# A change to a kernel

A Trainium2 kernel in Tile. Each change is traced through the code before it is run; then its result is given, and at the end why.

## The inputs

From the reference program:

~~~python
D_MODEL = 1024
BATCH = 1
SEQ = 512
DEPTH = 1
HEAD_DIM = 64
N_HEADS_A = 8
N_KV_A = 2
GQA_GROUP = N_HEADS_A // N_KV_A
N_HEADS_B = 8
WIDTH_A = N_HEADS_A * HEAD_DIM
WIDTH_B = N_HEADS_B * HEAD_DIM
KV_WIDTH_A = N_KV_A * HEAD_DIM
IN_WIDTH = WIDTH_A + 2 * KV_WIDTH_A + 3 * WIDTH_B
D_FF = 2816
CONV_WIDTH = 3
GRID_W = 64
ROPE_THETA = 10000.0
ROPE_AXIS_DIM = HEAD_DIM // 2
Q_BLOCK = 128
DIL_BLOCK = 64
DILATED_PATTERNS = ((128, 1), (512, 4), (2048, 16))
NORM_EPS = 1e-6
NEG_INF = -1e30
CTX_LEN = 256
EPS = 1e-6
MIX_WIDTH = D_MODEL
SSD_INNER = MIX_WIDTH // 2
SSD_HEAD_DIM = 64
SSD_HEADS = SSD_INNER // SSD_HEAD_DIM
SSD_GROUPS = 2
SSD_HEADS_PER_GROUP = SSD_HEADS // SSD_GROUPS
SSD_STATE = 128
CONV_WIDTH_2 = 5
CONV_DIM = SSD_INNER + 2 * SSD_GROUPS * SSD_STATE
CHUNK = 128
DT_MIN = 0.001
DT_MAX = 0.1
ATTN_WIDTH = MIX_WIDTH - SSD_INNER
ATTN_Q_HEADS = ATTN_WIDTH // HEAD_DIM
ATTN_KV_HEADS = 2
Q_PER_KV = ATTN_Q_HEADS // ATTN_KV_HEADS
WINDOW = 128
TOP_K = 2
def setup_inputs(seed=0):
    out = dict(first_inputs(seed))
    for name, value in second_inputs(seed + 1).items():
        if name != "x":
            out[name + "_2"] = value
    return out
def setup_inputs(seed=0):
    import zlib
    import numpy as np
    out = dict(_drawn_inputs(seed))
    spreads = {}
    factors = {'conv_b': 4.175,
     'ctx_2': 4.016,
     'b_ada_2': 3.927,
     'norm1_2': 8.0,
     'conv_b_2': 8.0,
     'd_skip_2': 200.0,
     'ssd_norm_2': 8.0,
     'attn_sinks_2': 8.0,
     'norm2_2': 7.364,
     'b_group_2': 8.0,
     'b_expert_2': 8.0,
     'norm_final_2': 23.6}
    for name, (base, spread) in spreads.items():
        noise = np.random.default_rng([zlib.crc32(name.encode()), seed]).standard_normal(out[name].shape)
        drawn = base * np.exp(spread * noise) if base else spread * noise
        out[name] = jnp.asarray(drawn.astype(out[name].dtype))
    for name, factor in factors.items():
        out[name] = (out[name] * factor).astype(out[name].dtype)
    return out
~~~

## The kernel

This version passes the check below. Parts that the changes do not touch are left out, as marked.

~~~python
from contextlib import ExitStack
import numpy as np
import concourse.bass as bass
import concourse.tile as tile
from concourse import mybir
from concourse.bass import ds
# ... lines 7 to 12 stand in the diff
PSUM = bass.MemoryType.PSUM
P = 128
T = 512
D = 1024
NT = T // P
# ... lines 18 to 21 left out
NCTX = 256
# ... lines 23 to 25 left out
NEG = -1e30
def _tables():
# ... lines 28 to 47 left out
    mask2 = np.where(dist <= 128, 0.0, NEG)
    iota256 = np.broadcast_to(np.arange(256)[None], (P, 256))
    slot = np.arange(16)[None] * P + p
    parts = {
        "ident": (p == j), "triF": (p <= j), "triB": (p >= j), "triS": (p < j), "triG": (p > j),
        "ones": np.ones((P, P)), "ca": tok(ca), "sa": tok(sa), "cb": tok(cb), "sb": tok(sb),
        "mask2": mask2, "iota256": iota256, "slot": slot,
# ... lines 55 to 58 left out
    off, at = {}, 0
# ... lines 60 to 65 left out
    bias = []
# ... lines 67 to 78 left out
    off, at = {}, 0
# ... lines 80 to 84 left out
_ROFF, _NR = _offsets(_ROW)
def _layout(i):
# ... lines 87 to 90 left out
    r = {"x": a["x"][0], "ctx": a["ctx_2"][0], "const": _CONST, "bias": _BIAS}
# ... lines 92 to 99 left out
    z, xbc, dt, q, k, v = np.split(w, np.cumsum([512, 1024, 16, 512, 128]), axis=1)
# ... lines 101 to 117 left out
    r["vec"] = np.concatenate([vec[n] for n, _ in _VEC], 1)
    b = a["b_ada_2"][0]
    row = {"qag": a["qa_norm_g"][_PERM], "kag": a["ka_norm_g"][_PERM], "dtb": a["dt_bias_2"].reshape(-1),
           "alog": a["a_log_2"].reshape(-1), "dskip": a["d_skip_2"].reshape(-1), "sink": a["attn_sinks_2"].reshape(-1),
           "rb": np.concatenate([a["b_group_2"][0], a["b_expert_2"][0]]),
# ... lines 123 to 128 stand in the diff
        self.dbg = dbg or {}
        self.n = 0
    def dump(self, name, ap):
        if name in self.dbg:
            self.nc.gpsimd.dma_start(self.dbg[name], ap)
    def name(self, s):
        self.n += 1
# ... lines 136 to 143 stand in the diff
    def v(self, name, i=None, n=1):
        o, w = _VOFF[name]
        return self.vec[:, o:o + w] if i is None else self.vec[:, o + i:o + i + n]
    def open_wp(self, es, wbufs, hbufs, **kw):
        self.wbufs, self.hbufs = wbufs, hbufs
        self.wp = self.pool(es, self.name("wp"), **kw)
    def evac(self, i):
        return False
    def wsplit(self, src, n):
        nc = self.nc
        raw = self.wp.tile([P, 1088], F32, tag="wraw", bufs=self.wbufs, name=self.name("wraw"))
        nc.sync.dma_start(raw[:, :n], src)
        h = self.wp.tile([P, 1088], F32R, tag="wh", bufs=self.hbufs, name=self.name("wh"))
        l = self.wp.tile([P, 1088], F32R, tag="wl", bufs=self.hbufs, name=self.name("wl"))
        nc.scalar.activation(h[:, :n], raw[:, :n], AF.Copy)
        nc.vector.tensor_tensor(l[:, :n], raw[:, :n], h[:, :n], ALU.subtract)
        return h, l
    def wraw(self, src, n):
        raw = self.wp.tile([P, 1088], F32, tag="wraw", bufs=self.wbufs, name=self.name("wraw"))
        self.nc.sync.dma_start(raw[:, :n], src)
        return raw
    def mm3(self, ps, lh, ll, rh, rl, first, last):
        mm = self.nc.tensor.matmul
        mm(ps, lh, rh, start=first, stop=False, skip_group_check=True)
        mm(ps, lh, rl, start=False, stop=False, skip_group_check=True)
        mm(ps, ll, rh, start=False, stop=last, skip_group_check=True)
    def rstd(self, ss, scale, n, pool):
        nc = self.nc
        v = pool.tile([P, 16], F32, tag="rs_v", bufs=3, name=self.name("rsv"))
        nc.vector.tensor_scalar(v[:, :n], ss, scale, EPS, op0=ALU.mult, op1=ALU.add)
# ... lines 174 to 176 left out
    def rownorm(self, xt, pool, junk):
        nc = self.nc
        ss = pool.tile([P, 16], F32, tag="rs_s", bufs=6, name=self.name("rss"))
        nc.scalar.activation(junk, xt, AF.Square, accum_out=ss[:, :1])
        return self.rstd(ss[:, :1], 1.0 / D, 1, pool)
    def rope(self, out, xin, cos, sin, nt, nh, pool):
# ... lines 183 to 186 left out
        for t in range(nt):
# ... lines 188 to 191 left out
            nc.vector.tensor_tensor(a1, xi, cos[:, t, None, :].to_broadcast([P, nh, 64]), ALU.mult)
            nc.gpsimd.tensor_tensor(a2[:, :, :32], xi[:, :, 32:], sin[:, t, None, :32].to_broadcast([P, nh, 32]), ALU.mult)
            nc.gpsimd.tensor_tensor(a2[:, :, 32:], xi[:, :, :32], sin[:, t, None, 32:].to_broadcast([P, nh, 32]), ALU.mult)
            nc.vector.tensor_tensor(out[:, t], a1, a2, ALU.add)
    def headnorm(self, out, psv, nt, nh, pool):
# ... lines 197 to 202 left out
        nc.vector.reduce_sum(out=ss[:, :g], in_=sq[:, :g * 64].rearrange("p (g d) -> p g d", d=64), axis=AX.X)
        r = self.rstd(ss[:, :g], 1.0 / 64, g, pool)
        for t in range(nt):
            nc.vector.tensor_tensor(out[:, t], psv[:, t], r[:, t * nh:(t + 1) * nh, None].to_broadcast([P, nh, 64]), ALU.mult)
    def transT(self, tok, c0, nt=NT, tag="tp"):
        ps = self.ps(tag)
        for t in range(nt):
            self.nc.tensor.transpose(ps[:, t * P:(t + 1) * P], tok[:, t, c0:c0 + P], self.c("ident"))
        return ps
    def stack(self, st, ps, e, n, scale):
        nc = self.nc
        src = ps[64 * e:64 * e + 64, :n]
        if isinstance(scale, float):
            nc.scalar.activation(st[0:64, :n], src, AF.Copy, scale=scale)
            s2 = scale
        else:
            nc.scalar.activation(st[0:64, :n], src, AF.Copy, scale=scale[64 * e:64 * e + 64])
            s2 = scale[0:64]
        nc.vector.scalar_tensor_tensor(st[64:128, :n], src, s2, st[0:64, :n], op0=ALU.mult, op1=ALU.subtract)
    def swap(self, st2, st, n):
        self.nc.gpsimd.tensor_copy(st2[0:64, :n], st[64:128, :n])
        self.nc.gpsimd.tensor_copy(st2[64:128, :n], st[0:64, :n])
# ... lines 225 to 231 stand in the diff
        nconst = _CONST.shape[1]
        self.const = cp.tile([P, nconst], F32, name="const")
        self.vec = cp.tile([P, _NV], F32, name="vec")
        self.row = cp.tile([P, _NR - 3 * D], F32, name="row")
        self.mhalf = cp.tile([P, 16], F32, name="mhalf")
# ... lines 237 to 240 left out
        self.qbg8 = cp.tile([P, 1], F32, name="qbg8")
    def setup2(self, pool):
# ... lines 243 to 246 left out
        nc.scalar.dma_start(self.row, A["row"][:, :_NR - 3 * D].to_broadcast([P, _NR - 3 * D]))
        for i, g in ((0, "qag"), (2, "kag")):
            o, _ = _ROFF[g]
# ... lines 250 to 252 left out
            nc.vector.tensor_tensor(self.tabs[:, i], ca, gr[:, None, :].to_broadcast([P, NT, 64]), ALU.mult)
            nc.vector.tensor_tensor(self.tabs[:, i + 1, :, :32], sa[:, :, :32], gr[:, None, 32:].to_broadcast([P, NT, 32]), ALU.mult)
            nc.vector.tensor_tensor(self.tabs[:, i + 1, :, 32:], sa[:, :, 32:], gr[:, None, :32].to_broadcast([P, NT, 32]), ALU.mult)
        nc.vector.tensor_scalar(self.tabs[:, 0:2], self.tabs[:, 0:2], 0.125, None, op0=ALU.mult)
        nc.vector.tensor_scalar(self.qbg8, self.v("qbg"), 0.125, None, op0=ALU.mult)
    def norm_transpose(self, src, nt, tp, H, L, scale, bias=None, F=None):
        nc = self.nc
        xn = []
        for t in range(nt):
# ... lines 262 to 264 left out
            xn.append(xh)
        w = nt * P
        for k in range(NK):
            ps = self.ps("tp")
            for t in range(nt):
                nc.tensor.transpose(ps[:, t * P:(t + 1) * P], xn[t][:, k * P:(k + 1) * P], self.c("ident"))
            if F is not None:
                nc.scalar.activation(F[:, k, :w], ps[:, :w], AF.Identity, scale=scale(k), bias=bias(k))
            elif bias is None:
                nc.scalar.activation(H[:, k, :w], ps[:, :w], AF.Copy, scale=scale(k))
                nc.vector.scalar_tensor_tensor(L[:, k, :w], ps[:, :w], scale(k), H[:, k, :w], op0=ALU.mult, op1=ALU.subtract)
# ... lines 276 to 295 left out
    def softmax(self, S_ps, pool, bias=None):
        nc = self.nc
        nm = pool.tile([P, 4], F32, tag="nm", bufs=4, name=self.name("nm"))
        pt = pool.tile([P, 512], F32, tag="pt", bufs=3, name=self.name("pt"))
# ... lines 300 to 306 left out
        nc.scalar.activation(pt, src, AF.Exp, bias=nm[:, 0:1], accum_out=nm[:, 2:3])
# ... lines 308 to 311 left out
        ps = self.ps("tp")
        for k in range(4):
            self.nc.tensor.transpose(ps[:, k * P:(k + 1) * P], pt[:, k * P:(k + 1) * P], self.c("ident"))
# ... lines 315 to 318 left out
    def attention(self, pool, getq, getk, getv, mH, mL, gain, bias=None):
# ... lines 320 to 323 left out
        for pr in range(4):
            qs, ks, bt = nxt
            o = self.ps("o")
            for qt in range(NT):
                if qt == 1 and pr < 3:
                    nxt = prep(pr + 1)
                PTs = []
                for e in range(2):
                    S = self.ps("s")
                    nc.tensor.matmul(S, qs[e][:, qt * P:(qt + 1) * P], ks[e][0], start=True, stop=False)
                    nc.tensor.matmul(S, qs[e][:, qt * P:(qt + 1) * P], ks[e][1], start=False, stop=True)
                    pt = self.softmax(S, pool, bt[e][:, 384 - P * qt:896 - P * qt] if bias else None)
                    PT = pool.tile([P, 512], F32, tag="PT", bufs=5, name=self.name("PT"))
# ... lines 337 to 366 left out
    def block1_attention(self, es):
# ... lines 368 to 373 left out
        with ExitStack() as e1:
# ... lines 375 to 389 left out
            st = self.pool(es, "st1")
# ... lines 391 to 422 left out
            kS = []
# ... lines 424 to 435 left out
                        a = st.tile([P, 512], F32R, tag="qs", bufs=4, name=self.name("qs"))
# ... lines 437 to 456 left out
        def bias(h):
            b = st.tile([P, 896], F32, tag="bias", bufs=4, name=self.name("bias"))
# ... lines 459 to 473 left out
    def ffn(self, es):
# ... lines 475 to 482 left out
        tp = self.pool(es, "fft")
        for lo, hi in ((0, 6), (6, 12), (12, 17), (17, 22)):
            gH, gL = [], []
            for i in range(lo, hi):
                uu = []
                for g in range(2):
# ... lines 489 to 497 left out
                    nc.scalar.activation(u, ps, AF.Identity, scale=cw[1], bias=self.v("cb", ch))
# ... lines 499 to 502 left out
                    uu.append(u)
# ... lines 504 to 506 left out
                nc.scalar.activation(h, uu[0], AF.Copy)
                nc.gpsimd.tensor_tensor(l, uu[0], h, op=ALU.subtract)
                gH.append(h)
                gL.append(l)
            nk = hi - lo
            for c in range(2):
                pss = [self.ps(g) for g in ("s", "s", "tp", "tp")]
                for k0 in range(0, nk, 2):
                    m = min(2, nk - k0)
                    wh, wl = [x[:, :m * 512].rearrange("p (k n) -> p k n", k=m) for x in self.wsplit(A["wd"][c][:, lo + k0:lo + k0 + m, :], m * 512)]
                    for t in range(NT):
                        for k in range(m):
                            kk = k0 + k
                            self.mm3(pss[t], gH[kk][:, t * P:(t + 1) * P], gL[kk][:, t * P:(t + 1) * P], wh[:, k, :], wl[:, k, :], kk == 0, kk == nk - 1)
# ... lines 521 to 524 left out
    def open2(self, es, es2):
        cp = self.cp2 = self.pool(es, "cp2", side="right")
        self.modT = cp.tile([P, 48, 2], F32, name="modT")
        self.g1b = cp.tile([P, D], F32, name="g1b")
        self.g2b = cp.tile([P, D], F32, name="g2b")
        self.aff = [cp.tile([P, 8], F32, name=f"aff{i}") for i in range(3)]
# ... lines 531 to 536 stand in the diff
        self.v2 = kv.tile([P, 6, P], F32, name="v2")
    def open_ctx(self, es):
        self.ap = self.pool(es, "adap", side="right")
        self.cA = self.pool(es, "ctxA", side="right")
        self.ces = es
# ... lines 542 to 545 left out
    def ada(self):
        nc, A, tp = self.nc, self.A, self.ap
        for t, n in ((self.g1b, "bg1"), (self.g2b, "bg2")):
            o, w = _ROFF[n]
            nc.scalar.dma_start(t, A["row"][:, o:o + w].to_broadcast([P, w]))
        nc.vector.tensor_scalar(self.cwh[:, :40], self.v("cw2"), 0.5, None, op0=ALU.mult)
# ... lines 552 to 557 stand in the diff
        nc.vector.scalar_tensor_tensor(sc, th, 1.0, self.v("cc"), op0=ALU.add, op1=ALU.mult)
        nc.vector.tensor_scalar(sc, sc, 0.5, None, op0=ALU.mult)
        s3 = sc.rearrange("p (k c) -> p k c", c=2)
        for r in range(3):
# ... lines 562 to 570 left out
            for j in range(4):
                nc.scalar.activation(mr[32 * j:32 * j + 2, :], ps[32 * j:32 * j + 2, :], AF.Copy)
            pt = self.ps("o")
            for b in range(4):
                nc.tensor.transpose(pt[:, b * P:(b + 1) * P], mr[:, b * P:(b + 1) * P], self.c("ident"))
            m = self.modT[:, r * 16:(r + 1) * 16, :]
            nc.vector.tensor_copy(m.rearrange("p (j b) c -> p b j c", j=4), pt.rearrange("p (b j q) -> p b j q", b=4, q=32)[:, :, :, :2])
            nc.vector.tensor_tensor(m, m, self.v("bada")[:, r * 16:(r + 1) * 16, None].to_broadcast([P, 16, 2]), ALU.add)
            if r > 0:
                g, j0 = (self.g1b, 0) if r == 1 else (self.g2b, 2)
                for j in range(2):
                    pb = self.ps("o")
                    q = 32 * (j0 + j)
                    nc.tensor.matmul(pb, self.c("ident")[:, q:q + 1].to_broadcast([P, P]), mr, start=True, stop=True)
                    o = g[:, j * 512:(j + 1) * 512]
                    nc.vector.tensor_tensor(o, pb, o, ALU.add)
            for i, (rr, blk, col, g) in enumerate(((0, 8, 0, "n1"), (0, 8, 1, "n1"), (2, 32, 0, "n2"))):
                if rr == r:
                    nc.vector.scalar_tensor_tensor(self.aff[i], self.modT[:, blk:blk + 8, col], 1.0, self.v(g), op0=ALU.add, op1=ALU.mult)
# ... lines 590 to 592 left out
    def rw(self, name):
        o, w = _ROFF[name]
        return self.row[:, o:o + w]
    def conv5(self, out, ps, ct, n, pool):
# ... lines 597 to 600 left out
        nc.scalar.activation(t[:, :n], ps, AF.Identity, scale=w(2), bias=self.cwh[:, 40 + ct:41 + ct])
# ... lines 602 to 609 left out
        k = [pool.tile([P, 64], F32, tag=f"sp{i}", bufs=1, name=self.name("sp"))[:, :n] for i in range(4)]
        e, s, s2, p = k
        nc.vector.scalar_tensor_tensor(e, z, -1.0, z, op0=ALU.mult, op1=ALU.max)
        nc.scalar.activation(e, e, AF.Exp, scale=-1.0)
# ... lines 614 to 623 left out
    def tok_layout(self, xsT, BT, xs_tok, B_tok, nch, tag="tp"):
# ... lines 625 to 628 left out
                nc.tensor.transpose(ps[:, i * P:(i + 1) * P], xsT[i][:, c * P:(c + 1) * P], self.c("ident"))
# ... lines 630 to 634 left out
                    nc.tensor.transpose(ps[:, (2 * c + g) * P:(2 * c + g + 1) * P], BT[:, g, (c0 + c) * P:(c0 + c + 1) * P], self.c("ident"))
            nc.vector.tensor_copy(B_tok[:, c0:c0 + 2, :].rearrange("p c n -> p (c n)"), ps)
    def decays(self, dt, nch, cp, tp, tag="tp"):
        nc = self.nc
        n = nch * 8
        nc.vector.tensor_tensor(dt, dt, self.rw("dtb")[:, None, :].to_broadcast([P, nch, 16]), ALU.add)
        self.softplus(dt.rearrange("p c h -> p (c h)"), nch * 16, tp)
        mk = lambda s: cp.tile([P, 2, nch, 8], F32, name=self.name(s))
        a, acs, eacs, etot, dec = mk("a"), mk("acs"), mk("eacs"), mk("etot"), mk("dec")
        eA = self.expA.rearrange("p (d h) -> p d h", d=2)
        dt4 = dt.rearrange("p c (d h) -> p d c h", d=2)
        for d in range(2):
            nc.vector.scalar_tensor_tensor(a[:, d], dt4[:, d], -1.0, eA[:, d, None, :].to_broadcast([P, nch, 8]), op0=ALU.mult, op1=ALU.mult)
        ps = self.ps(tag)
        af = a.rearrange("p d c h -> p d (c h)")
        nc.tensor.matmul(ps[:, 0:n], self.c("triF"), af[:, 0], start=True, stop=True)
        nc.tensor.matmul(ps[:, n:2 * n], self.c("triB"), af[:, 1], start=True, stop=True)
        nc.tensor.matmul(ps[:, 2 * n:4 * n], self.c("ones"), a.rearrange("p d c h -> p (d c h)"), start=True, stop=True)
        nc.tensor.matmul(ps[:, 4 * n:5 * n], self.c("triG"), af[:, 0], start=True, stop=True)
        nc.tensor.matmul(ps[:, 5 * n:6 * n], self.c("triS"), af[:, 1], start=True, stop=True)
        fl = lambda x: x.rearrange("p d c h -> p (d c h)")
        nc.vector.tensor_copy(fl(acs), ps[:, :2 * n])
        nc.scalar.activation(fl(eacs), fl(acs), AF.Exp)
        nc.scalar.activation(fl(etot), ps[:, 2 * n:4 * n], AF.Exp)
        nc.scalar.activation(fl(dec), ps[:, 4 * n:6 * n], AF.Exp)
        for d in range(2):
            nc.vector.tensor_tensor(dec[:, d], dec[:, d], dt4[:, d], ALU.mult)
        return a, acs, eacs, etot, dec
    def state(self, xs_tok, B_tok, dec, d, c, tp, tag="s"):
# ... lines 664 to 667 left out
        ps = self.ps(tag)
# ... lines 669 to 676 left out
    def context(self):
        nc, A, tp = self.nc, self.A, self.cA
        xsT = [tp.tile([P, NCTX], F32, name=f"cxs{i}") for i in range(4)]
        BT = tp.tile([P, 2, NCTX], F32, name="cBT")
        dt = tp.tile([P, 2, 16], F32, name="cdt")
        kt = tp.tile([P, 2, P], F32, name="ckt")
        with ExitStack() as e1:
# ... lines 684 to 701 left out
                            nc.tensor.transpose(ps[:, (2 * j + t) * P:(2 * j + t + 1) * P], xc[:, t, (k0 + j) * P:(k0 + j + 1) * P], self.c("ident"))
# ... lines 703 to 705 left out
            with ExitStack() as e2:
                t2 = self.pool(e2, "ctxv", side="right")
                for c in range(3):
                    ps = self.ps("o")
                    for half in range(2):
                        w = self.craw(A["w2"][c][:, 4 * half:4 * half + 4, :], 1024)[:, :1024].rearrange("p (k n) -> p k n", k=4)
                        for i in range(2):
                            for k in range(4):
                                kk = 4 * half + k
                                nc.tensor.matmul(ps[:, i * NCTX:(i + 1) * NCTX], w[:, k, i * P:(i + 1) * P], hcT[:, kk, :],
                                                 start=kk == 0 and i == 0, stop=kk == NK - 1, skip_group_check=True)
                    for i in range(2):
                        ct = 2 * c + i
                        self.conv5(xsT[ct] if ct < 4 else BT[:, ct - 4, :], ps[:, i * NCTX:(i + 1) * NCTX], ct, NCTX, t2)
                ws = [self.craw(A["w2k"][:, 4 * half:4 * half + 4, :], 1088).rearrange("p (k n) -> p k n", k=4) for half in range(2)]
                for t in range(2):
# ... lines 722 to 724 left out
                    nc.scalar.activation(kt[:, t, :], ps[:, :P], AF.Copy)
                    nc.scalar.activation(self.v2[:, 4 + t, :], ps[:, P:2 * P], AF.Copy)
                    nc.vector.tensor_copy(dt[:, t, :], ps[:, 2 * P:272])
        self.kstack2(self.transT(kt, 0, 2, "o"), 512, 256)
        with ExitStack() as e1:
            tp = self.pool(e1, "ctxC", side="right")
            xs_tok = tp.tile([P, 2, 512], F32, name="cxst")
            B_tok = tp.tile([P, 2, 256], F32, name="cBt")
            self.tok_layout(xsT, BT, xs_tok, B_tok, 2, "o")
            a, acs, eacs, etot, dec = self.decays(dt, 2, tp, tp, "o")
            for d, order in ((0, (0, 1)), (1, (1, 0))):
                h = self.h0[d]
                ps = self.state(xs_tok, B_tok, dec, d, order[0], tp, "o")
                nc.scalar.activation(h, ps, AF.Copy)
                ps = self.state(xs_tok, B_tok, dec, d, order[1], tp, "o")
                self.advance(h, h, etot, d, order[1], ps)
        for d in range(2):
            self.dump(f"h0{d}", self.h0[d])
    def kstack2(self, ps, o, n):
        nc = self.nc
        for e in range(2):
            a, b = self.kS[e]
            src = ps[64 * e:64 * e + 64, :n]
            nc.scalar.activation(a[0:64, o:o + n], src, AF.Copy)
            nc.vector.tensor_tensor(a[64:128, o:o + n], src, a[0:64, o:o + n], ALU.subtract)
            nc.gpsimd.tensor_copy(b[0:64, o:o + n], a[64:128, o:o + n])
            nc.gpsimd.tensor_copy(b[64:128, o:o + n], a[0:64, o:o + n])
    def block2_mix(self):
        nc, A = self.nc, self.A
# ... lines 754 to 760 stand in the diff
        qtok = sp.tile([P, NT, 512], F32, name="q2")
        dt = sp.tile([P, NT, 16], F32, name="dt2")
        with ExitStack() as e1:
            hp = self.pool(e1, "hx")
            hH = hp.tile([P, NK, T], F32R, name="hxH")
            hL = hp.tile([P, NK, T], F32R, name="hxL")
            with ExitStack() as e2:
                tp = self.pool(e2, "hxt")
# ... lines 769 to 774 stand in the diff
                    wh, wl = [x[:, :1024].rearrange("p (k n) -> p k n", k=4) for x in self.wsplit(A["w2"][c][:, 4 * half:4 * half + 4, :], 1024)]
                    for i in range(2):
# ... lines 777 to 779 left out
                for i in range(2):
                    ct = 2 * c + i
                    o = xsT[ct] if ct < 4 else BT[:, ct - 4, :] if ct < 6 else CT[:, ct - 6, :]
# ... lines 783 to 786 left out
            def kvdt(t, ps):
                kn = tp.tile([P, P], F32, tag="kn2", bufs=2, name=self.name("kn2"))
                nc.scalar.activation(kn, ps[:, :P], AF.Copy)
                nc.scalar.activation(self.v2[:, t, :], ps[:, P:2 * P], AF.Copy)
                nc.vector.tensor_copy(dt[:, t, :], ps[:, 2 * P:272])
                self.rope(kt[:, t:t + 1, :].rearrange("p t (h d) -> p t h d", d=64), kn.rearrange("p (t h d) -> p t h d", t=1, d=64),
                          cb[:, t:t + 1], sb[:, t:t + 1], 1, 2, tp)
# ... lines 794 to 800 stand in the diff
                    th = tp.tile([P, 512], F32, tag="cvt", bufs=2, name=self.name("zth"))
                    nc.scalar.activation(th, ps, AF.Tanh, scale=0.5)
                    nc.vector.scalar_tensor_tensor(sz[:, 2 * u:2 * u + 2, c * 256:(c + 1) * 256], th.rearrange("p (t n) -> p t n", t=2), 1.0,
                                                   ps.rearrange("p (t n) -> p t n", t=2), op0=ALU.add, op1=ALU.mult)
                return f
            def qf(c):
                def f(u, ps):
                    qn = tp.tile([P, 512], F32, tag="cv", bufs=2, name=self.name("qn2"))
                    nc.scalar.activation(qn, ps, AF.Copy)
# ... lines 810 to 816 left out
        self.wes.close()
        mes = ExitStack()
        mx = self.pool(mes, "mx2")
        self.mH = mx.tile([P, 8, T], F32R, name="m2H")
        self.mL = mx.tile([P, 8, T], F32R, name="m2L")
        with ExitStack() as e1:
# ... lines 823 to 830 stand in the diff
            for i in range(4):
                ps = self.ps("tp")
                for c in range(4):
                    nc.tensor.transpose(ps[:, c * P:(c + 1) * P], sz[:, c, i * P:(i + 1) * P], self.c("ident"))
                g = self.gsh[:, i:i + 1]
                nc.scalar.activation(self.mH[:, i, :], ps, AF.Copy, scale=g)
                nc.vector.scalar_tensor_tensor(self.mL[:, i, :], ps, g, self.mH[:, i, :], op0=ALU.mult, op1=ALU.subtract)
            self.dump("ssd", sz)
        es.close()
        self.es2.close()
        with ExitStack() as e1:
            self.open_wp(e1, 3, 2)
            tp = self.pool(e1, "op2t")
            for c in range(4):
                ws = [[x[:, :1024].rearrange("p (k n) -> p k n", k=4) for x in self.wsplit(A["wo2"][s, c], 1024)] for s in range(2)]
                for u in range(2):
                    ps = self.ps()
                    for j in range(2):
                        t = 2 * u + j
                        for k in range(8):
                            wh, wl = ws[k // 4]
                            self.mm3(ps[:, j * 256:(j + 1) * 256], self.mH[:, k, t * P:(t + 1) * P], self.mL[:, k, t * P:(t + 1) * P], wh[:, k % 4, :], wl[:, k % 4, :], k == 0, k == 7)
                    tmp = tp.tile([P, 512], F32, tag="tmp", bufs=2, name=self.name("tmp"))
                    o = self.xt[:, 2 * u:2 * u + 2, c * 256:(c + 1) * 256]
                    t3 = tmp.rearrange("p (t n) -> p t n", t=2)
                    nc.vector.tensor_tensor(t3, ps.rearrange("p (t n) -> p t n", t=2), self.g1b[:, None, c * 256:(c + 1) * 256].to_broadcast([P, 2, 256]), ALU.mult)
# ... lines 857 to 864 stand in the diff
            for d in range(2):
                c = n if d == 0 else 3 - n
# ... lines 867 to 877 stand in the diff
        q3 = lambda x: x.rearrange("p (h q) -> p h q", q=64)
        cs = slice(c * P, (c + 1) * P)
# ... lines 880 to 922 stand in the diff
        nc.scalar.activation(t3, sz[:, c, :], AF.Square, accum_out=ss[:, :1])
        r = self.rstd(ss[:, :1], 1.0 / 2048, 1, tp)
        nc.vector.tensor_scalar(sz[:, c, :], sz[:, c, :], r[:, :1], None, op0=ALU.mult)
    def q2stack(self, tp, qtok, pr):
        ps = self.transT(qtok, pr * P)
        r = []
        for e in range(2):
            q = tp.tile([P, T], F32R, tag="q2s", bufs=4, name=self.name("q2s"))
            self.stack(q, ps, e, T, 0.125)
            r.append(q)
        return r
# ... lines 934 to 986 stand in the diff
        self.xH = rp.tile([P, NT, D], F32R, name="xH")
        self.xL = rp.tile([P, NT, D], F32R, name="xL")
# ... lines 989 to 993 left out
        with ExitStack() as e1:
            tp = self.pool(e1, "rt", side="right")
# ... lines 996 to 999 left out
            for t in range(NT):
# ... lines 1001 to 1003 left out
                nc.scalar.activation(self.xH[:, t, :], xh, AF.Copy)
                nc.gpsimd.tensor_tensor(self.xL[:, t, :], xh, self.xH[:, t, :], op=ALU.subtract)
                xn.append(xh)
            for k in range(NK):
                ps = self.ps("tp")
                for t in range(NT):
                    nc.tensor.transpose(ps[:, t * P:(t + 1) * P], xn[t][:, k * P:(k + 1) * P], self.c("ident"))
                nc.scalar.activation(h2T[:, k, :], ps, AF.Identity, scale=self.aff[2][:, k:k + 1], bias=self.modT[:, 24 + k, 0:1])
# ... lines 1012 to 1022 left out
            TT(lg, ps[:, :144].rearrange("p (t e) -> p t e", t=NT), self.rw("rb")[:, None, :].to_broadcast([P, NT, 36]), ALU.add)
# ... lines 1024 to 1026 left out
            def first_max(src, n):
                m, eq, ix, oh = new(NT), new(NT, n), new(NT), new(NT, n)
                V.reduce_max(out=m, in_=src, axis=AX.X)
                TT(eq, src, m[:, :, None].to_broadcast([P, NT, n]), ALU.is_equal)
                STT(eq, eq, -64.0, io[:, None, :n].to_broadcast([P, NT, n]), op0=ALU.mult, op1=ALU.add)
                V.tensor_reduce(out=ix, in_=eq, axis=AX.X, op=ALU.min)
# ... lines 1033 to 1041 left out
            pr = new(NT, 4, 8)
# ... lines 1043 to 1047 left out
            m2, i2, _ = first_max(sel, 8)
# ... lines 1049 to 1059 left out
            E = new(2 * NT, 32)
# ... lines 1061 to 1067 left out
                nc.tensor.matmul(o, self.c("triS"), As[:, t], start=True, stop=t == 0)
# ... lines 1069 to 1077 left out
            cn, nb, c2 = new(32), new(32, 4), new(32)
# ... lines 1079 to 1105 left out
            for i, src in enumerate((self.dest, wk)):
                for k in range(2):
                    pt = self.ps("tp")
                    for t in range(NT):
                        nc.tensor.transpose(pt[:, t * P:(t + 1) * P], src[:, k, t:t + 1].to_broadcast([P, P]), self.c("ident"))
# ... lines 1111 to 1146 left out
        nc.scalar.activation(th, pg, AF.Tanh, scale=0.5)
        nc.vector.scalar_tensor_tensor(th, th, 1.0, pg, op0=ALU.add, op1=ALU.mult)
        nc.vector.tensor_tensor(th, pu, th, ALU.mult)
        ps = self.ps("tp")
        for f in range(4):
            nc.tensor.transpose(ps[:, f * P:(f + 1) * P], th[:, f * P:(f + 1) * P], self.c("ident"))
        at = tp.tile([P, 4, P], F32, tag="at", bufs=2, name=self.name("at"))
# ... lines 1154 to 1166 left out
                ps = self.ps("tp")
# ... lines 1168 to 1170 left out
    def open_mw(self, es):
        self.mbufs = 9
        self.mw = self.pool(es, "mwp", reuse_waits="tile")
# ... lines 1174 to 1211 left out
    def overflow(self):
        nc, tc, A = self.nc, self.tc, self.A
        with ExitStack() as e1:
# ... lines 1215 to 1218 left out
            nc.vector.tensor_scalar(slot, self.c("slot")[:, :1], float(NE * CAP), None, op0=ALU.add)
            n = nc.values_load(self.nov[0:1, :], min_val=0, max_val=16)
            with tc.For_i(0, n, 1) as i:
                e = nc.values_load(self.ovexp[0:1, ds(i, 1)], engines=[mybir.EngineType.SP], min_val=0, max_val=NE - 1)
                def wload(W, a, b):
                    w = tp.tile([P, 2048], F32, tag="ow", bufs=4, name=self.name("ow"))
                    nc.sync.dma_start(w, W[ds(e, 1), :, a:b, :].rearrange("a p k n -> p (a k n)"))
# ... lines 1226 to 1231 left out
                for W in (A["mg"], A["mu"]):
                    ps = self.ps()
                    for half in range(2):
                        w = wload(W, 4 * half, 4 * half + 4).rearrange("p (k n) -> p k n", k=4)
# ... lines 1236 to 1238 left out
                    gu.append(ps)
# ... lines 1240 to 1251 left out
    def final(self, es):
        nc, A = self.nc, self.A
        tp = self.pool(es, "fin")
        nf = tp.tile([P, D], F32, name="nfb")
        o, w = _ROFF["nf"]
        nc.scalar.dma_start(nf, A["row"][:, o:o + w].to_broadcast([P, w]))
# ... lines 1258 to 1260 left out
            nc.vector.scalar_tensor_tensor(y, self.xt[:, t, :], r[:, :1], nf, op0=ALU.mult, op1=ALU.mult)
            nc.sync.dma_start(self.out[t * P:(t + 1) * P, :], y)
    def run(self):
# ... lines 1264 to 1272 stand in the diff
                    self.ffn(e2)
# ... lines 1274 to 1279 stand in the diff
                self.route(e)
                self.moe()
                mes.close()
                self.overflow()
            with ExitStack() as e:
                self.final(e)
_INS = ["x", "ctx", "const", "bias", "vec", "row", "w1", "wo1", "wu", "wd", "wada", "w2", "w2k", "wo2", "wr", "mg", "mu", "md"]
# ... lines 1287 to 1297 left out
~~~

## The check

Each version is built for the chip and then run in the instruction-level simulator with its race detector on. The run must end, and the outputs must be finite and agree with the reference within bounds. A version can fail by a data race, a semaphore race, a deadlock, NaN or inf, wrong values, a read of memory that it has not written, or a refusal by the build. The simulator fills memory that was never written with NaN and refuses most reads of bytes that still belong to an earlier tile. Tile gives a tile its slot at its first write; tiles of one tag take their slots in the order in which the code first writes them, while other ready work may be reordered; a deadlock over slots is found when the kernel is built.

## Change 1, to the kernel above

~~~diff
--- before.py
+++ after.py
@@ -7,6 +7,7 @@
 F32 = mybir.dt.float32
 F32R = mybir.dt.float32r
 I32 = mybir.dt.int32
+BF16 = mybir.dt.bfloat16
 AF = mybir.ActivationFunctionType
 ALU = mybir.AluOpType
 AX = mybir.AxisListType
@@ -123,6 +124,7 @@
            "bg1": b[2 * D:3 * D], "bg2": b[5 * D:6 * D], "nf": a["norm_final_2"]}
     r["row"] = np.concatenate([row[n] for n, _ in _ROW])[None]
     return {k: c(v) for k, v in r.items()}
+PS1 = dict(mm=3, s=2, tp=2, o=1)
 class K:
     def __init__(self, tc, A, out, dbg=None):
         self.tc, self.nc, self.A, self.out = tc, tc.nc, A, out
@@ -136,8 +138,11 @@
         return f"{s}_{self.n}"
     def pool(self, es, name, bufs=1, **kw):
         return es.enter_context(self.tc.tile_pool(name=name, bufs=bufs, **kw))
+    def open_ps(self, es, **bufs):
+        self.psb = bufs
+        self.psp = self.pool(es, self.name("psp"), 1, space=PSUM)
     def ps(self, tag="mm"):
-        return self.psp.tile([P, 512], F32, tag=tag, bufs={"mm": 3, "s": 2, "tp": 2, "o": 1}[tag], name=self.name("ps"))
+        return self.psp.tile([P, 512], F32, tag=tag, bufs=self.psb[tag], name=self.name("ps"))
     def c(self, name):
         o, w = _COFF[name]
         return self.const[:, o:o + w]
@@ -225,7 +230,6 @@
     def setup(self, es):
         self.es = es
         nc, A = self.nc, self.A
-        self.psp = self.pool(es, "psp", 1, space=PSUM)
         cp = self.cp = self.pool(es, "cp")
         self.wes = ExitStack()
         self.open_wp(self.wes, 3, 2)
@@ -531,6 +535,9 @@
         self.cwh = cp.tile([P, 48], F32, name="cwh")
         self.gsh = cp.tile([P, 4], F32, name="gsh")
         self.expA = cp.tile([P, 16], F32, name="expA")
+        self.nsink = cp.tile([P, 8], F32, name="nsink")
+        self.identb = cp.tile([P, P], BF16, name="identb")
+        self.maskb = cp.tile([P, 2, P], BF16, name="maskb")
         kv = self.pool(es2, "kvp", side="right")
         self.h0 = [kv.tile([P, 512], F32, name=f"h0_{d}") for d in range(2)]
         self.kS = [[kv.tile([P, 768], F32R, name=f"k2_{e}_{i}") for i in range(2)] for e in range(2)]
@@ -552,6 +559,10 @@
         nc.vector.tensor_scalar(self.cwh[:, 40:], self.v("cb2"), 0.5, None, op0=ALU.mult)
         nc.vector.tensor_scalar(self.gsh, self.v("gs"), 0.5, None, op0=ALU.mult)
         nc.scalar.activation(self.expA, self.rw("alog"), AF.Exp)
+        nc.vector.tensor_scalar(self.nsink, self.rw("sink"), -1.0, None, op0=ALU.mult)
+        nc.vector.tensor_copy(self.identb, self.c("ident"))
+        for j in range(2):
+            nc.vector.tensor_copy(self.maskb[:, j], self.c("mask2")[:, 256 * j:256 * j + P])
         th = tp.tile([P, 16], F32, name="ath")
         sc = tp.tile([P, 16], F32, name="asc")
         nc.scalar.activation(th, self.v("cc"), AF.Tanh, scale=0.5)
@@ -754,7 +765,6 @@
         es = ExitStack()
         sp = self.pool(es, "ssdp", side="right")
         xs_tok = sp.tile([P, 4, 512], F32, name="xst")
-        B_tok = sp.tile([P, 4, 256], F32, name="Btk")
         BT = sp.tile([P, 2, T], F32, name="BT")
         CT = sp.tile([P, 2, T], F32, name="CT")
         sz = sp.tile([P, NT, 512], F32, name="sz")
@@ -769,6 +779,7 @@
                 self.norm_transpose(self.xt, NT, tp, hH, hL, lambda k: self.aff[0][:, k:k + 1], lambda k: self.modT[:, k, 0:1])
             tp = self.pool(e1, "in2t")
             xsT = [tp.tile([P, T], F32, name=f"xsT{i}") for i in range(4)]
+            B_tok = tp.tile([P, 4, 256], F32, name="Btk")
             for c in range(4):
                 pss = [self.ps() for _ in range(2)]
                 for half in range(2):
@@ -794,7 +805,7 @@
             self.inproj_tok(hH, hL, A["w2k"], kvdt, width=272)
             self.tok_layout(xsT, BT, xs_tok, B_tok, 4)
             hpool = self.pool(es, "ssdh", side="right")
-            st = self.ssd_states(hpool, xs_tok, B_tok, dt)
+            st = self.ssd_states(hpool, tp, xs_tok, B_tok, dt)
             self.kstack2(self.transT(kt, 0), 0, 512)
             def zf(c):
                 def f(u, ps):
@@ -823,8 +834,10 @@
             tp = self.pool(e1, "ssdt")
             ap = self.pool(e1, "at2")
             q0 = self.q2stack(ap, qtok, 0)
+            Z = self.ssd_seg(tp, 0, st[1])
             for i in range(4):
-                self.ssd_chunk(tp, i, st, xs_tok, BT, CT, sz, dt)
+                self.ssd_chunk(tp, i, st, Z, xs_tok, BT, CT, sz, dt)
+                Z = self.ssd_seg(tp, i + 1, st[1]) if i < 3 else None
                 q1 = self.q2stack(ap, qtok, i + 1) if i < 3 else None
                 self.attention2(ap, i, q0)
                 q0 = q1
@@ -857,8 +870,8 @@
                     nc.vector.tensor_tensor(o, t3, o, ALU.add)
         mes.close()
         self.dump("x3", self.xt)
-    def ssd_states(self, tp, xs_tok, B_tok, dt):
-        a, acs, eacs, etot, dec = self.decays(dt, 4, tp, tp)
+    def ssd_states(self, cp, tp, xs_tok, B_tok, dt):
+        a, acs, eacs, etot, dec = self.decays(dt, 4, cp, tp)
         H = [[None] * 4, [None] * 4]
         h = [self.h0[0], self.h0[1]]
         for n in range(4):
@@ -867,11 +880,19 @@
                 H[d][c] = h[d]
                 if n < 3:
                     ps = self.state(xs_tok, B_tok, dec, d, c, tp)
-                    h2 = tp.tile([P, 512], F32, name=self.name("h"))
+                    h2 = cp.tile([P, 512], F32, name=self.name("h"))
                     self.advance(h2, h[d], etot, d, c, ps)
                     h[d] = h2
         return H, a, acs, eacs
-    def ssd_chunk(self, tp, c, st, xs_tok, BT, CT, sz, dt):
+    def ssd_seg(self, tp, c, a):
+        nc = self.nc
+        Z = []
+        for d, m in ((0, "triF"), (1, "triB")):
+            z = tp.tile([P, 8, P], F32, tag="Z", bufs=3, name=self.name("Z"))
+            nc.gpsimd.tensor_tensor(z, self.c(m)[:, None, :].to_broadcast([P, 8, P]), a[:, d, c, :, None].to_broadcast([P, 8, P]), op=ALU.mult)
+            Z.append(z.rearrange("p h i -> p (h i)"))
+        return Z
+    def ssd_chunk(self, tp, c, st, Z, xs_tok, BT, CT, sz, dt):
         nc = self.nc
         H, a, acs, eacs = st
         dsk = self.rw("dskip")
@@ -880,43 +901,39 @@
         pc = self.ps()
         for g in range(2):
             nc.tensor.matmul(pc[:, g * P:(g + 1) * P], BT[:, g, cs], CT[:, g, cs], start=True, stop=True)
-        cbm = tp.tile([P, 2, 2, P], F32, tag="cbm", bufs=2, name=self.name("cbm"))
+        cbm = tp.tile([P, 2, 2, P], F32, tag="cbm", bufs=1, name=self.name("cbm"))
         for d, m in ((0, "triF"), (1, "triB")):
             nc.vector.tensor_tensor(cbm[:, d], pc[:, :256].rearrange("p (g i) -> p g i", g=2), self.c(m)[:, None, :].to_broadcast([P, 2, P]), ALU.mult)
-        W = []
+        dx = []
+        for d in range(2):
+            x = tp.tile([P, 512], F32, tag="dx", bufs=2, name=self.name("dx"))
+            nc.gpsimd.tensor_tensor(q3(x), q3(xs_tok[:, c, :]), dt[:, c, 8 * d:8 * d + 8, None].to_broadcast([P, 8, 64]), op=ALU.mult)
+            dx.append(x)
+        t3 = tp.tile([P, 512], F32, tag="yd", bufs=2, name=self.name("yd"))
+        nc.gpsimd.tensor_tensor(q3(t3), q3(xs_tok[:, c, :]), dsk[:, :, None].to_broadcast([P, 8, 64]), op=ALU.mult)
+        W = [[None] * 2, [None] * 2]
         for g in range(2):
-            E = []
-            for d, m in ((0, "triF"), (1, "triB")):
-                pb = self.ps()
-                for r in range(4):
-                    h = 4 * g + r
-                    nc.tensor.matmul(pb[:, r * P:(r + 1) * P], a[:, d, c, h:h + 1].to_broadcast([P, P]), self.c(m), start=True, stop=True)
-                e = tp.tile([P, 512], F32, tag=f"E{d}", bufs=3 - d, name=self.name("E"))
-                for r in range(4):
-                    h = 4 * g + r
-                    nc.vector.tensor_scalar(e[:, r * P:(r + 1) * P], pb[:, r * P:(r + 1) * P], acs[:, d, c, h:h + 1], 0.0, op0=ALU.subtract, op1=ALU.min)
-                nc.scalar.activation(e, e, AF.Exp)
-                for r in range(4):
-                    h = 4 * g + r
-                    nc.vector.scalar_tensor_tensor(e[:, r * P:(r + 1) * P], e[:, r * P:(r + 1) * P], dt[:, c, 8 * d + h:8 * d + h + 1], cbm[:, d, g], op0=ALU.mult, op1=ALU.mult)
-                E.append(e)
-            nc.gpsimd.tensor_tensor(E[0], E[0], E[1], op=ALU.add)
-            W.append(E[0])
+            pb = self.ps()
+            for d, m in ((0, "triG"), (1, "triS")):
+                nc.tensor.matmul(pb, self.c(m), Z[d][:, g * 512:(g + 1) * 512], start=d == 0, stop=d == 1)
+            e = tp.tile([P, 512], F32, tag="E", bufs=2, name=self.name("E"))
+            nc.scalar.activation(e, pb, AF.Exp)
+            for d in range(2):
+                w = tp.tile([P, 512], F32, tag="W", bufs=4, name=self.name("W"))
+                nc.vector.tensor_tensor(w.rearrange("p (r i) -> p r i", r=4), e.rearrange("p (r i) -> p r i", r=4), cbm[:, d, g, None, :].to_broadcast([P, 4, P]), ALU.mult)
+                W[d][g] = w
         po = []
         for d in range(2):
             p2 = self.ps()
             for g in range(2):
                 nc.tensor.matmul(p2[:, g * 256:(g + 1) * 256], CT[:, g, cs], H[d][c][:, g * 256:(g + 1) * 256], start=True, stop=True)
-            t = tp.tile([P, 512], F32, tag=f"yo{d}", bufs=2, name=self.name("yo"))
+            t = tp.tile([P, 512], F32, tag="yo", bufs=2, name=self.name("yo"))
             nc.vector.tensor_tensor(q3(t), q3(p2), eacs[:, d, c, :, None].to_broadcast([P, 8, 64]), ALU.mult)
-            po.append(t)
-        t3 = tp.tile([P, 512], F32, tag="yd", bufs=2, name=self.name("yd"))
-        nc.gpsimd.tensor_tensor(q3(t3), q3(xs_tok[:, c, :]), dsk[:, :, None].to_broadcast([P, 8, 64]), op=ALU.mult)
-        nc.gpsimd.tensor_tensor(po[0], po[0], po[1], op=ALU.add)
-        nc.gpsimd.tensor_tensor(t3, t3, po[0], op=ALU.add)
+            nc.gpsimd.tensor_tensor(t3, t3, t, op=ALU.add)
         py = self.ps()
         for h in range(8):
-            nc.tensor.matmul(py[:, h * 64:(h + 1) * 64], W[h // 4][:, (h % 4) * P:(h % 4 + 1) * P], xs_tok[:, c, h * 64:(h + 1) * 64], start=True, stop=True)
+            for d in range(2):
+                nc.tensor.matmul(py[:, h * 64:(h + 1) * 64], W[d][h // 4][:, (h % 4) * P:(h % 4 + 1) * P], dx[d][:, h * 64:(h + 1) * 64], start=d == 0, stop=d == 1)
         nc.vector.tensor_tensor(t3, py, t3, ALU.add)
         nc.vector.tensor_tensor(sz[:, c, :], t3, sz[:, c, :], ALU.mult)
         ss = tp.tile([P, 16], F32, tag="rs_s", bufs=4, name=self.name("yss"))
@@ -934,53 +951,73 @@
     def attention2(self, tp, pr, qs2):
         nc = self.nc
         o = self.ps("o")
+        kv = (2 * pr) // 4
+        kS = self.kS[kv]
+        nm = tp.tile([P, 6, NT, 2], F32, tag="nm2", bufs=2, name=self.name("nm2"))
+        sk = self.nsink[:, 2 * pr:2 * pr + 2]
         for qt in range(NT):
             lo, hi = max(0, qt - 1), min(NT - 1, qt + 1)
             nk = hi - lo + 1
             n = nk * P
-            PTs = []
+            qs = [q[:, qt * P:(qt + 1) * P] for q in qs2]
+            if n == 256:
+                b = self.ps("s")
+                S1 = [b[:, :256], b[:, 256:]]
+            else:
+                S1 = [self.ps("s")[:, :n] for _ in range(2)]
             for e in range(2):
-                h = 2 * pr + e
-                kS = self.kS[h // 4]
-                qs = qs2[e][:, qt * P:(qt + 1) * P]
-                S1 = self.ps("s")
                 for i in range(2):
-                    nc.tensor.matmul(S1[:, :n], qs, kS[i][:, lo * P:(hi + 1) * P], start=i == 0, stop=i == 1)
-                S2 = self.ps("s")
+                    nc.tensor.matmul(S1[e], qs[e], kS[i][:, lo * P:(hi + 1) * P], start=i == 0, stop=False, skip_group_check=True)
+                ends = ([0] if qt > 0 else []) + ([1] if qt < NT - 1 else [])
+                for j in ends:
+                    nc.tensor.matmul(S1[e][:, (n - P) * j:(n - P) * j + P], self.identb, self.maskb[:, j], start=False, stop=j == ends[-1], skip_group_check=True)
+            S2 = self.ps("s")
+            for e in range(2):
                 for i in range(2):
-                    nc.tensor.matmul(S2[:, :256], qs, kS[i][:, 512:768], start=i == 0, stop=i == 1)
-                pt = tp.tile([P, 640], F32, tag="pt2", bufs=3, name=self.name("pt2"))
-                nm = tp.tile([P, 8], F32, tag="nm2", bufs=4, name=self.name("nm2"))
-                m0 = (lo - qt + 1) * P
-                nc.vector.tensor_tensor_reduce(out=pt[:, :n], in0=S1[:, :n], in1=self.c("mask2")[:, m0:m0 + n], scale=1.0, scalar=-3e38,
-                                               op0=ALU.add, op1=ALU.max, accum_out=nm[:, 0:1])
-                nc.vector.reduce_max(out=nm[:, 1:2], in_=S2[:, :256], axis=AX.X)
-                sk = self.rw("sink")[:, h:h + 1]
-                nc.vector.tensor_scalar(nm[:, 2:3], nm[:, 0:1], nm[:, 1:2], sk, op0=ALU.max, op1=ALU.max)
-                nc.vector.tensor_scalar(nm[:, 2:3], nm[:, 2:3], -1.0, None, op0=ALU.mult)
-                nc.scalar.activation(pt[:, n:n + 256], S2[:, :256], AF.Exp, bias=nm[:, 2:3], accum_out=nm[:, 4:5])
-                nc.scalar.activation(pt[:, :n], pt[:, :n], AF.Exp, bias=nm[:, 2:3], accum_out=nm[:, 3:4])
-                nc.scalar.activation(nm[:, 5:6], sk, AF.Exp, bias=nm[:, 2:3])
-                nc.vector.tensor_scalar(nm[:, 6:7], nm[:, 3:4], nm[:, 4:5], nm[:, 5:6], op0=ALU.add, op1=ALU.add)
-                nc.vector.reciprocal(nm[:, 7:8], nm[:, 6:7])
-                nc.vector.tensor_scalar(pt[:, :n + 256], pt[:, :n + 256], nm[:, 7:8], None, op0=ALU.mult)
-                PT = tp.tile([P, 640], F32, tag="PT2", bufs=5, name=self.name("PT2"))
-                nb = nk + 2
-                for b0, b1 in ((0, 3), (3, nb)) if nb == 5 else ((0, 4),):
-                    p1 = self.ps("tp")
-                    for i in range(b0, b1):
-                        nc.tensor.transpose(p1[:, (i - b0) * P:(i - b0 + 1) * P], pt[:, i * P:(i + 1) * P], self.c("ident"))
+                    nc.tensor.matmul(S2[:, 256 * e:256 * e + 256], qs[e], kS[i][:, 512:768], start=i == 0, stop=i == 1)
+            if n == 256:
+                nc.vector.reduce_max(out=nm[:, 0, qt], in_=b.rearrange("p (e k) -> p e k", e=2), axis=AX.X, negate=True)
+            else:
+                for e in range(2):
+                    nc.vector.reduce_max(out=nm[:, 0, qt, e:e + 1], in_=S1[e], axis=AX.X, negate=True)
+            nc.vector.reduce_max(out=nm[:, 1, qt], in_=S2.rearrange("p (e k) -> p e k", e=2), axis=AX.X, negate=True)
+            nc.vector.tensor_tensor(nm[:, 0, qt], nm[:, 0, qt], sk, ALU.min)
+            nc.vector.tensor_tensor(nm[:, 2, qt], nm[:, 0, qt], nm[:, 1, qt], ALU.min)
+            nb = nk + 2
+            pt = tp.tile([P, 1280], F32, tag="pt2", bufs=2, name=self.name("pt2"))
+            for e in range(2):
+                p1 = pt[:, e * nb * P:(e + 1) * nb * P]
+                nc.scalar.activation(p1[:, :n], S1[e], AF.Exp, bias=nm[:, 2, qt, e:e + 1], accum_out=nm[:, 3, qt, e:e + 1])
+                nc.scalar.activation(p1[:, n:], S2[:, 256 * e:256 * e + 256], AF.Exp, bias=nm[:, 2, qt, e:e + 1], accum_out=nm[:, 4, qt, e:e + 1])
+            PT = tp.tile([P, 1280], F32, tag="PT2", bufs=2, name=self.name("PT2"))
+            for j, b0 in enumerate(range(0, 2 * nb, 4)):
+                b1 = min(b0 + 4, 2 * nb)
+                p1 = self.ps("tp")
+                for i in range(b0, b1):
+                    nc.tensor.transpose(p1[:, (i - b0) * P:(i - b0 + 1) * P], pt[:, i * P:(i + 1) * P], self.c("ident"))
+                if j == 1:
+                    nc.vector.tensor_copy(PT[:, b0 * P:b1 * P], p1[:, :(b1 - b0) * P])
+                else:
                     nc.scalar.activation(PT[:, b0 * P:b1 * P], p1[:, :(b1 - b0) * P], AF.Copy)
-                PTs.append(PT)
-            nb = nk + 2
-            for i in range(nb):
-                blk = lo + i if i < nk else 4 + i - nk
-                for e in range(2):
-                    kv = (2 * pr + e) // 4
-                    nc.tensor.matmul(o[64 * e:64 * e + 64, qt * P:(qt + 1) * P], self.v2[:, blk, 64 * kv:64 * kv + 64], PTs[e][:, i * P:(i + 1) * P],
-                                     start=i == 0, stop=i == nb - 1, skip_group_check=True)
-        nc.scalar.activation(self.mH[:, 4 + pr, :], o, AF.Copy)
-        nc.vector.tensor_tensor(self.mL[:, 4 + pr, :], o, self.mH[:, 4 + pr, :], ALU.subtract)
+            for e in range(2):
+                for i in range(nb):
+                    blk = lo + i if i < nk else 4 + i - nk
+                    j = e * nb + i
+                    nc.tensor.matmul(o[:, qt * P + 64 * e:qt * P + 64 * e + 64], PT[:, j * P:(j + 1) * P], self.v2[:, blk, 64 * kv:64 * kv + 64],
+                                     start=i == 0, stop=i == nb - 1)
+        nc.vector.tensor_tensor(nm[:, 0], nm[:, 2], sk[:, None, :].to_broadcast([P, NT, 2]), ALU.subtract)
+        nc.scalar.activation(nm[:, 5], nm[:, 0], AF.Exp)
+        nc.vector.tensor_tensor(nm[:, 3], nm[:, 3], nm[:, 4], ALU.add)
+        nc.vector.tensor_tensor(nm[:, 3], nm[:, 3], nm[:, 5], ALU.add)
+        nc.vector.reciprocal(nm[:, 3], nm[:, 3])
+        on = tp.tile([P, 512], F32, tag="on2", bufs=1, name=self.name("on2"))
+        g3 = lambda x: x.rearrange("p (g d) -> p g d", d=64)
+        nc.vector.tensor_tensor(g3(on), g3(o), nm[:, 3].rearrange("p t e -> p (t e)")[:, :, None].to_broadcast([P, 8, 64]), ALU.mult)
+        ps = self.ps("tp")
+        for t in range(NT):
+            nc.tensor.transpose(ps[:, t * P:(t + 1) * P], on[:, t * P:(t + 1) * P], self.c("ident"))
+        nc.scalar.activation(self.mH[:, 4 + pr, :], ps, AF.Copy)
+        nc.vector.tensor_tensor(self.mL[:, 4 + pr, :], ps, self.mH[:, 4 + pr, :], ALU.subtract)
     def route(self, es):
         nc, A = self.nc, self.A
         rp = self.rp = self.pool(es, "rp", side="right")
@@ -1264,9 +1301,12 @@
         with ExitStack() as es:
             self.setup(es)
             with ExitStack() as e:
+                self.open_ps(e, **PS1)
                 self.block1_attention(e)
             self.es2 = ExitStack()
             self.open2(es, self.es2)
+            pes = ExitStack()
+            self.open_ps(pes, mm=3, s=2, tp=2, o=1)
             with ExitStack() as e:
                 self.open_ctx(e)
                 with ExitStack() as e2:
@@ -1274,6 +1314,7 @@
                 self.ada()
                 self.context()
             self.block2_mix()
+            es.enter_context(pes)
             with ExitStack() as e:
                 mes = ExitStack()
                 self.open_mw(mes)
~~~

### Trace

**Step 1. The hunks in order.**
- Adds the `BF16` name.
- Adds `PS1 = dict(mm=3, s=2, tp=2, o=1)`.
- `open_ps` stores counts in `self.psb` and opens a PSUM pool. `ps()` takes `bufs=self.psb[tag]`.
- `setup` no longer opens `psp`.
- `cp2` gains `nsink` (32 B), `identb` (256 B) and `maskb` (512 B), and `ada` fills them.
- `B_tok` moves from `ssdp` to `in2t`. `ssd_states` takes two pools.
- The mixing loop computes `Z` through `ssd_seg`, tag `Z`, 3 slots of 4 KiB.
- `ssd_chunk`: decay exponents come from two accumulating matmuls. Tags are `dx` 2, `E` 2, `W` 4, `yo` 2, `yd` 2, `cbm` 1.
- `attention2`: mask added by the PE, maxima of both heads together, `pt2`/`PT2` of 1280 columns with 2 slots, output token-major in `o`, division at the end, then a transpose.
- `run`: block 1 gets `PS1`. A second pool `pes` has `mm=3, s=2, tp=2, o=1` and is handed to `es` after `block2_mix`.

**Step 2. PSUM pools.** Does each fit, and is any tile requested with none open? 3+2+2+1 = 8 banks of 2 KiB, the whole of PSUM. `PS1`'s pool closes with `e` before `open_ps(pes, ...)`. Between them stands `open2`, whose printed lines make only SBUF tiles. `context`, `ada` and `ffn` run inside `pes`, and `es.enter_context(pes)` keeps it alive for the MoE and `overflow`. All four tags exist in both dictionaries. No fault here.

**Step 3. New constants.** `nsink` is read as `sk` in `attention2` and is written in `ada` by `tensor_scalar(self.nsink, self.rw("sink"), -1.0, ...)`. `identb` and `maskb` are written there too, and `ada()` precedes `block2_mix()`. `maskb[:, 0]` takes mask columns 0..127 and `maskb[:, 1]` takes 256..383, the left and right neighbour blocks. The value -1e30 stays finite in bf16. The identity is exact.

**Step 4. `B_tok` and the pools of `ssd_states`.** Is anything in `in2t` read after `e1` ends? `B_tok` is written by `tok_layout` and read by `self.state`, both inside `e1`. `a`, `acs`, `eacs` come from `mk`, which uses `cp`, now `hpool`, under `es`. The `h2` tiles are also from `cp`. The survivors live long enough.

**Step 5. Decay algebra.** For d=0, `Z` holds a[p]·(p<=i), and the stationary `triG` (p>j) gives the sum over j<p<=i, which is acs[i]-acs[j] for i>j and 0 otherwise. For d=1, `Z` holds a[p]·(p>=i), and `triS` (p<j) gives the sum over i<=p<j. Their sum is the forward exponent above the diagonal, the backward one below it and 0 on it. `cbm[:, 0]` keeps i>=j and `cbm[:, 1]` keeps i<=j, so the diagonal counts for both directions, as before. `dt` moved from the weight into `dx[d]`, the same product.

**Step 6. Accumulation in `py`.** Head h runs d=0 with start and then d=1. The start of head h+1 clears the bank's bits. The Trainium skill's PSUM page says that such a clear touches bits and leaves data, and head h has already finished adding. The sums stand.

**Step 7. Slots in `ssd_chunk`.** `Z`: chunk 0 takes slots 0 and 1. `ssd_seg(1)` takes slot 2, and its second tile waits for the first tile of chunk 0, whose readers are chunk 0's `pb` matmuls, earlier in code. `W` has four tiles for four slots, all read by `py`. `E` two, `dx` two, `yo` two: each is released by work that needs no later tile of its tag. The `mm` tiles `pc`, `pb`, `pb`, `p2`, `p2`, `py` are each drained promptly. No cycle.

**Step 8. SBUF growth.** `ssdt` holds Z 12288, cbm 2048, dx 4096, yd 4096, E 4096, W 8192 and yo 4096 bytes, 38912 before small tiles. `at2` holds q2s 8192, pt2 10240, PT2 10240, on2 2048 and nm2 384, 31104. Against the old tags this is roughly 14 KiB more, with 4 KiB of `B_tok` and some temporaries gone. The `cp` lines are partly left out, so the total cannot be formed exactly. A rough sum is close to but below 208 KiB. This stays a small open risk.

**Step 9. `attention2`, qt = 0.** lo=0, hi=1, nk=2, n=256. `b = self.ps("s")` is one tile, with halves for e=0 and e=1. Head 0's group completes before head 1's start clears the bits, so its values stay. `S2` is the second tile of tag `s`. Live `s` tiles: 2, for 2 slots. The exps then read both and release them.

**Step 10. `attention2`, qt = 1.** lo=0, hi=2, nk=3, n=384. The else branch runs: `S1 = [self.ps("s")[:, :n] for _ in range(2)]`, two tiles. Their first writes are the matmuls with `start=i == 0`, and they take both `s` slots once qt=0's tiles are released. Then comes `S2 = self.ps("s")`, a third tile, first written by `matmul(S2[:, 256 * e:...], ...)`. Can a slot come free before that write?

The readers of `S1[0]` are `reduce_max(out=nm[:, 0, qt, 0:1], in_=S1[0])` and `activation(p1[:, :n], S1[e], AF.Exp, bias=nm[:, 2, qt, e:e + 1])`. The bias is written by `tensor_tensor(nm[:, 2, qt], nm[:, 0, qt], nm[:, 1, qt], ALU.min)`, and `nm[:, 1, qt]` by `reduce_max(..., in_=S2...)`. That reads `S2`, whose first write waits for a slot. `S1[1]` has the same exp at e=1.

So the `S2` write needs the release of `S1[0]` or `S1[1]`, each release needs its exp, the exp needs nm row 2, and nm row 2 needs `S2`. This is a closed cycle.

**Step 11. Could the count be other than 2?** `self.psb` is set last by `self.open_ps(pes, mm=3, s=2, tp=2, o=1)` before `block2_mix`, and `ps()` passes exactly `self.psb["s"]`. The old code kept S1 and S2 of one head, two tiles, and released them before the next head. Reordering cannot help: tiles of one tag are first written in code order, and the dependency is data.

**Step 12. Remainder of `attention2`.** `o` is written in separate 64-column groups that run one after another. The sum `nm[3]+nm[4]+exp(-max+sink)` uses `nm[:, 2] - sk` = -max + sink, correct. `ends` stops on its last element for qt 0 to 3. `kv = (2*pr)//4` serves both heads of a pair. No further fault shows.

**Step 13. Weighing.** The `s` cycle arises at pr=0, qt=1 on every schedule, and a deadlock over slots is found when the kernel is built. The space question is only possible, and the rough sum leaves room. The forecast is a deadlock over the two `s` slots, with the third live `s` tile in the n=384 case never obtaining a bank.

Verdict before the run: it deadlocks (chance of passing: 3 in 100).

### Result

The version deadlocked.

~~~text
DeadlockException: Deadlock detected!
Tile ps_1351_8038 (needed by I-8039, InstMatmult from kernel.py::977) is waiting for a slot of tag 's' of pool 'psp_612' (bufs=2); all of that tag's slots are held by ps_1349_8028, ps_1350_8029.
Tile wh_1558_9191 (needed by I-9193, InstActivation from kernel.py::163) is waiting for a slot of tag 'wh' of pool 'wp_1546' (bufs=2); all of that tag's slots are held by wh_1548_9075, wh_1551_9081.
Tile wraw_1570_9311 (needed by I-9312, InstDMACopy from kernel.py::160) is waiting for a slot of tag 'wraw' of pool 'wp_1546' (bufs=3); all of that tag's slots are held by wraw_1557_9189, wraw_1560_9195, wraw_1567_9305.
If the tiles on a line above must be live at the same time, raise bufs= for their tag or give some of them another tag.
  line 1335, in kernel: with tile.TileContext(nc, schedule_with_timeline_sim=True) as tc:
~~~

## Trying a fix

Step 10 already found this fault. The first line of the message is its cycle: `ps_1351_8038` is `S2`, needed by I-8039 at kernel.py::977, and `ps_1349_8028` and `ps_1350_8029` are the two `S1` tiles filling tag `s` (bufs=2). A repair that keeps both `S1` tiles and `S2` live together must supply a third bank within eight.

~~~diff
--- before.py
+++ after.py
@@ -972,5 +972,5 @@
                 for j in ends:
                     nc.tensor.matmul(S1[e][:, (n - P) * j:(n - P) * j + P], self.identb, self.maskb[:, j], start=False, stop=j == ends[-1], skip_group_check=True)
-            S2 = self.ps("s")
+            S2 = self.ps()
             for e in range(2):
                 for i in range(2):
~~~

`S2` now takes an `mm` bank, so `s` holds at most the two `S1` tiles and PSUM stays at eight banks. Earlier `mm` tiles come from `ssd_chunk` and drain without attention; later ones wait only for the exps that read `S2`. The `wh` and `wraw` lines wait on projection matmuls that need `mH`, so they should clear as well. What remains is a possible fault the deadlock hid: the mask matmuls whose stop covers part of a group. Chance of passing: 85 in 100.

The patched version passed the check.

The run confirms that moving `S2` to `mm` removes the deadlock and that no hidden fault fails the check; it did not run on a chip. The patch cures the fault. It gives up an `mm` bank that `ssd_chunk` could hold, in the n = 256 case too, where `s` sufficed. "Earlier `mm` tiles come from `ssd_chunk` and drain without attention" is false of all but the first `S2`: earlier `S2` tiles are among them, and they are released by attention's own `reduce_max` and exps, which need no later `mm` tile.

## Why change 1 failed

The rule is in the message: tiles that must be live together need as many slots as there are tiles, in their own tag or in another. Before the change, each head formed its own maximum from one `S1` and one `S2`, so two `s` slots sufficed. Now both heads' `S1` are written before the one `S2` they share, and each head's exp needs its maximum over `S2`. Where the two `S1` do not share a bank, three tiles must be live together.

On a chip. The build stops while the instructions are being ordered, so no program exists and nothing reaches a chip.

The trace in hindsight. The forecast was right. Step 10 decided it, by following the exp's bias back to `S2`; step 11 confirmed the count of 2. Recounted: `ssdt` 38912 bytes, `at2` 31104, as stated. Step 8's "close to but below 208 KiB" and step 13's "leaves room" were guesses resting on left-out lines. The patched version settles space, since it leaves the SBUF tiles alone, and its pass also supports steps 5, 6 and 12 on values. The message does not name the head pair; pr=0, qt=1 follows from the code's order, as it is the first case with n = 384.

To carry over. When a change writes several tiles of one tag before the work that releases the first of them can run, count for each branch the tiles that must be live together, and compare the count with the pool's slots for that tag.
